# A change to a kernel

A Trainium2 kernel in raw Bass. Each change is traced through the code before it is run; then its result is given, and at the end why.

## The inputs

From the reference program:

~~~python
D_MODEL = 1024
BATCH = 1
SEQ = 256
DEPTH = 1
D_MIX = D_MODEL
D_LRU = D_MIX // 2
N_LRU_BLOCKS = 8
LRU_BLOCK = D_LRU // N_LRU_BLOCKS
CONV_WIDTH = 4
RG_C = 8.0
N_HEADS = 8
HEAD_DIM = (D_MIX - D_LRU) // N_HEADS
D_ATTN = N_HEADS * HEAD_DIM
ROT_DIM = HEAD_DIM // 4
ROPE_THETA = 500000.0
MOBA_BLOCK = 256
MOBA_TOPK = 3
Q_CHUNK = 8
MEM_LEN = 256
N_XHEADS = 4
XHEAD_DIM = D_MODEL // N_XHEADS
N_GROUPS = 4
EXPERTS_PER_GROUP = 8
N_EXPERTS = N_GROUPS * EXPERTS_PER_GROUP
EXPERT_TOPK = 2
D_FF_EXPERT = D_MODEL // 2
MOE_ROWS = 128
D_IN = 2 * D_LRU + 3 * D_ATTN
EPS = 1e-6
kernel_name = 'hymba_rglru_moba_hmoe_block'
~~~

The reference program's inputs, by name, type and shape:

~~~text
x: float32 [1, 256, 1024]
mem: float32 [1, 256, 1024]
norm_mix: float32 [1, 1024]
w_in: float32 [1, 1024, 2560]
conv_w: float32 [1, 4, 512]
conv_b: float32 [1, 512]
w_rg: float32 [1, 8, 64, 64]
b_rg: float32 [1, 512]
w_ig: float32 [1, 8, 64, 64]
b_ig: float32 [1, 512]
lru_lambda: float32 [1, 512]
norm_lru_out: float32 [1, 512]
norm_attn_out: float32 [1, 512]
w_out: float32 [1, 1024, 1024]
norm_cross: float32 [1, 1024]
norm_mem: float32 [1, 1024]
w_xq: float32 [1, 1024, 1024]
w_xkv: float32 [1, 1024, 2048]
w_xo: float32 [1, 1024, 1024]
norm_ffn: float32 [1, 1024]
w_router_group: float32 [1, 1024, 4]
b_router_group: float32 [1, 4]
w_router_expert: float32 [1, 1024, 32]
b_router_expert: float32 [1, 32]
w_gate_up: float32 [1, 32, 1024, 1024]
w_down: float32 [1, 32, 512, 1024]
norm_final: float32 [1024]
~~~

## The kernel

This version passes the check below. Parts that the changes do not touch are left out, as marked.

~~~python
from contextlib import ExitStack
import concourse.bass as bass
import numpy as np
from concourse import mybir
F32 = mybir.dt.float32
F32R = mybir.dt.float32r
I32 = mybir.dt.int32
ALU = mybir.AluOpType
ACT = mybir.ActivationFunctionType
AX = mybir.AxisListType
P = 128
D = 1024
S = 256
NH = S // P
KC = D // P
DL = 512
CT = DL // P
CONV = 4
HEADS = 8
HD = 64
HALF_ROT = 8
# ... lines 22 to 24 left out
EXPERTS = 32
PER_GROUP = EXPERTS // GROUPS
FF = 512
EPS = 1e-6
UNIT = 4096
# ... lines 30 to 32 left out
BATCHES = EXPERTS // BATCH
# ... lines 34 to 37 left out
STREAM = ["x_lru", "q", "k", "v", "g_lru", "xk0", "xk1", "out_lru", "out_attn", "xv0",
          "xq0", "xq1", "xv1", "xo0", "xo1"]
BY_COLUMNS = {"x_lru", "g_lru", "xk0", "xk1", "xq0", "xq1"}
HALVES = 2 * len(STREAM)
HALF = UNIT // 2
RAW = 4
# ... lines 44 to 50 stand in the diff
for _name, _cols in (("norm_mix", KC), ("norm_mem", KC), ("norm_cross", KC), ("norm_ffn", KC),
                     ("norm_lru_out", CT), ("norm_attn_out", CT), ("conv_b", CT), ("b_rg", CT),
                     ("b_ig", CT), ("lru_lambda", CT), ("conv_w", CONV * CT)):
    PARAMS[_name] = (sum(n for _, n in PARAMS.values()), _cols)
# ... lines 55 to 64 stand in the diff
        a, n = CONSTS[name]
        t[:, a:a + n] = value
    i = np.arange(P)
    put("ident", np.eye(P))
    put("before", i[:, None] < i[None, :])
    put("causal", np.where(np.arange(S)[None, :] - P <= i[:, None], 0.0, -BIG))
    put("ones", 1.0)
    put("iota", np.arange(EXPERTS)[None, :])
    rot = 2 * HALF_ROT
    inv_freq = np.float32(500000.0) ** (-np.arange(0, rot, 2, dtype=np.float32) / np.float32(rot))
    angle = np.arange(S, dtype=np.float32)[:, None] * inv_freq[None, :].astype(np.float32)
    for name, f in (("cos", np.cos), ("sin", np.sin)):
        put(name, f(angle).astype(np.float32).reshape(NH, P, HALF_ROT).transpose(1, 0, 2).reshape(P, -1))
    put("power", -0.5)
# ... lines 79 to 81 left out
def lay_out_dense(inputs):
    def columns(name, a):
        return np.asarray(inputs[name])[0].reshape(KC, P, -1).transpose(1, 0, 2)[:, :, a:a + 512]
    source = {"x_lru": ("w_in", 0), "g_lru": ("w_in", 512), "q": ("w_in", 1024), "k": ("w_in", 1536), "v": ("w_in", 2048),
              "xk0": ("w_xkv", 0), "xk1": ("w_xkv", 512), "xv0": ("w_xkv", 1024), "xv1": ("w_xkv", 1536),
              "xq0": ("w_xq", 0), "xq1": ("w_xq", 512), "xo0": ("w_xo", 0), "xo1": ("w_xo", 512)}
    t = np.zeros((HALVES, P, HALF), np.float32)
    for m in range(HALVES):
# ... lines 90 to 97 left out
        t[m] = block.reshape(P, HALF)
    return t
def lay_out_experts(inputs):
    gate_up = np.asarray(inputs["w_gate_up"])[0].reshape(EXPERTS, 2, CT, P, 2 * FF).transpose(0, 3, 1, 2, 4)
    down = np.asarray(inputs["w_down"])[0].reshape(EXPERTS, CT, P, 2, 512).transpose(0, 2, 3, 1, 4)
    return np.concatenate([gate_up.reshape(EXPERTS, P, 2 * UNIT), down.reshape(EXPERTS, P, UNIT)], axis=2)
def lay_out_late(inputs):
# ... lines 105 to 107 left out
    for n, name in enumerate(("w_rg", "w_ig")):
        w = np.asarray(inputs[name])[0]
        for b in range(w.shape[0]):
            r = HD * (b % 2)
            blocks[r:r + HD, n, b // 2, r:r + HD] = w[b]
    return np.concatenate([router.reshape(KC, P, N_ROUTES).transpose(1, 0, 2).reshape(P, -1),
                           np.broadcast_to(bias, (P, N_ROUTES)), blocks.reshape(P, -1)], axis=1)
# ... lines 115 to 122 stand in the diff
JOBS += [(f"gl{c}", 1) for c in range(2)]
JOBS += [("s0e", 1), ("s0o", 1)] + [(f"s1{c}", 1) for c in range(4)]
JOBS += [(f"xk{c}", 1) for c in range(4)]
JOBS += [(f"Tp{c}", 1) for c in range(6)]
JOBS += [(f"out{c}", 1) for c in (0, 1)] + [(f"pv{c}", 2) for c in range(2)]
JOBS += [(f"out{c}", 1) for c in (4, 5)] + [("ss", 1)] + [(f"out{c}", 1) for c in (2, 3, 6, 7)]
JOBS += [(f"Th{c}", 2) for c in (0, 1)] + [(f"xv{c}", 1) for c in (0, 1)] + [(f"Th{c}", 2) for c in (2, 3)]
JOBS += [(f"xq{c}", 1) for c in range(4)] + [("xv2", 1)]
JOBS += [(f"xs{c}", 2) for c in range(4)] + [("xv3", 1)]
JOBS += [(f"Txp{c}", 1) for c in range(4)]
JOBS += [(f"xpv{c}", 2) for c in range(4)]
JOBS += [(f"xo{c}", 1) for c in range(4)]
JOBS += [("Tf0", 1), ("Tf1", 1), ("Tf2", 1), ("route0", 1), ("rank0", 1), ("route1", 1), ("Tf3", 1), ("Tf4", 1), ("rank1", 1),
         ("over", 1)]
# ... lines 137 to 148 stand in the diff
    FILLS[_name], FREED_AFTER[_name] = _fills[_b], _reads[_b]
READS_IN_A = list(_reads)
def block_kernel(nc, x, mem, dense, w_expert, norm_final, early, late, out):
    with ExitStack() as ctx:
        def sb(name, shape, dt=F32):
            return ctx.enter_context(nc.sbuf_tensor(name, shape, dt))[:]
        def sem(name):
            return ctx.enter_context(nc.semaphore(name))
        with (nc.sbuf_tensor("landing", [P, 2 * UNIT], F32) as landing,
              nc.sbuf_tensor("split_w", [P, 3 * UNIT], F32R) as split_w,
              nc.sbuf_tensor("split_act", [P, 2 * UNIT], F32R) as split_act,
              nc.sbuf_tensor("work", [P, 4 * UNIT], F32) as work):
            landing, split_w, split_act, work = landing[:], split_w[:], split_act[:], work[:]
        ring = sb("ring", [P, UNITS * UNIT])
        ctab = sb("ctab", [P, N_CONSTS + N_PARAMS])
        after_routing = sb("after_routing", [P, D])
        latetab = after_routing[:, 0:(KC + 1) * N_ROUTES]
        res = sb("res", [P, NH, D])
        xg = sb("xg", [P, KC, P])
# ... lines 168 to 178 left out
        stat = sb("stat", [P, 64])
# ... lines 180 to 185 left out
        def scratch(u, off, n):
            return work[:, (u - 7) * UNIT + off:(u - 7) * UNIT + off + n]
        def spare(u, off, n):
            return ring[:, u * UNIT + off:u * UNIT + off + n]
        def const(name):
            a, n = CONSTS[name]
            return ctab[:, a:a + n]
        def param(name, c=None):
            a, n = PARAMS[name][0] + N_CONSTS, PARAMS[name][1]
            return ctab[:, a:a + n] if c is None else ctab[:, a + c:a + c + 1]
        def bank(b):
            return psum[:, b, :]
        def pb(job):
            return bank(BANK_OF[job])
        ident, ones, iota = const("ident"), const("ones"), const("iota")
        cos = const("cos").rearrange("p (h r) -> p h r", h=NH)
        sin = const("sin").rearrange("p (h r) -> p h r", h=NH)
        def tiles(ap, c=CT):
            return ap.rearrange("p (c t) -> p c t", c=c)
        xc = tiles(scratch(7, 0, 1024))
# ... lines 206 to 218 stand in the diff
        memraw = tiles(scratch(10, 0, 2048), NH)
        v = tiles(scratch(10, 0, 1024), NH)
        p0 = tiles(scratch(10, 1024, 1024), HEADS)
        xv = tiles(scratch(10, 0, 2048), NH)
        p1 = tiles(scratch(10, 2048, 2048), HEADS)
        xqT = tiles(scratch(10, 2048, 2048), KC)
        pTa = tiles(scratch(9, 2048, 2048), HEADS)
        pTb = tiles(scratch(8, 2064, 1024), HEADS)
        rope = scratch(10, 1024, 1024).rearrange("p (k n) -> p k n", k=4)
        xp = scratch(9, 2048, 2048).rearrange("p (h n k) -> p h n k", h=NH, n=XH)
        xpT = scratch(9, 0, 2048).rearrange("p (m n q) -> p m n q", m=NH, n=XH)
        sq = small[:, 0:D]
        xT = [tiles(t) for t in (xg.rearrange("p c t -> p (c t)"), ybuf)]
        bd = tiles(ybuf, 2 * CT)
        router = latetab[:, 0:KC * N_ROUTES].rearrange("p (c n) -> p c n", c=KC)
        route_bias = latetab[:, KC * N_ROUTES:]
        def pair(src, off, c):
            return tuple(src[:, off + HALF * part:off + HALF * part + HALF].rearrange("p (c t) -> p c t", c=c)
                         for part in range(2))
        def slot(m, c):
            return pair(split_w, UNIT * (m % SLOTS_W), c)
        xs_ = pair(split_act, 0, KC)
        ys_ = xs_
        hs_ = xs_
        ms_ = pair(split_act, UNIT, KC)
        def raw(m, c):
            return landing[:, HALF * (m % RAW):HALF * (m % RAW) + HALF].rearrange("p (c t) -> p c t", c=c)
        def chunks_of(m):
            return KC if STREAM[m // 2] in BY_COLUMNS else CT
        def rt(n, m=EXPERTS):
# ... lines 249 to 253 left out
        def half_source(m):
            return dense[m].rearrange("p (c n) -> p c n", c=chunks_of(m))
        loaded = [[sem(f"loaded{u}_{side}") for side in range(2)] for u in range(UNITS)]
        whole_loaded = [sem(f"whole_loaded{j}") for j in range(BATCH)]
        filled = [sem(f"filled{b}") for b in range(BANKS)]
# ... lines 259 to 265 stand in the diff
        router_loaded, bd_loaded = sem("router_loaded"), sem("bd_loaded")
        zeroed = sem("zeroed")
        dve_step, act_step, pool_step = sem("dve_step"), sem("act_step"), sem("pool_step")
        sumsq, meansq, rstd = sem("sumsq"), sem("meansq"), sem("rstd")
        late_sumsq = sem("late_sumsq")
        sub_rstd = sem("sub_rstd")
        normed_act, normed_dve = sem("normed_act"), sem("normed_dve")
# ... lines 273 to 311 left out
        SS, MS, RS = 0, 16, 32
# ... lines 313 to 318 left out
        def await_fill(eng, job):
            eng.wait_ge(filled[BANK_OF[job]], FILLS[job])
        def await_read(eng, job):
            eng.wait_ge(freed[BANK_OF[job]], FREED_AFTER[job])
        def await_first_read(eng, job):
            eng.wait_ge(freed[BANK_OF[job]], FREED_BEFORE[job] + 1)
        def await_split(eng, m):
            eng.wait_ge(w_lo, m + 1)
        def await_half_used(eng, m):
            if LAST_JOB[m]:
                await_fill(eng, LAST_JOB[m])
            else:
                eng.wait_ge(half_used, sum(j is None for j in LAST_JOB[:m + 1]))
        block = ctx.enter_context(nc.Block())
        @block.sync
        def _(sp):
            def load_expert(e, j, part, sides=range(2)):
                u = EXPERT_UNITS[j][part]
                for side in sides:
                    n = slice(HALF * side, HALF * side + HALF)
                    sp.dma_start(unit(u)[:, n], w_expert[e][:, UNIT * part:UNIT * part + UNIT][:, n]
                                 ).then_inc(loaded[u][side], 16)
            def load_part(e, j, part):
                u = EXPERT_UNITS[j][part]
                sp.dma_start(unit(u), w_expert[e][:, UNIT * part:UNIT * part + UNIT]).then_inc(loaded[u][1], 16)
# ... lines 344 to 346 left out
            def load_whole(e, j):
                u = EXPERT_UNITS[j][0]
                sp.dma_start(ring[:, u * UNIT:(u + 3) * UNIT], w_expert[e]).then_inc(whole_loaded[j], 16)
            def load_half(m):
                if m >= RAW:
                    await_split(sp, m - RAW)
# ... lines 353 to 367 stand in the diff
                if m == MIXER_DONE_AT:
                    await_fill(sp, "out7")
                    load_unit(7)
                    load_unit(8)
                load_half(m)
            await_split(sp, HALVES - 4)
            load_unit(1, (0,))
            await_fill(sp, "xs3")
            load_unit(10, (1,))
            for c in range(4):
                await_fill(sp, f"Txp{c}")
            load_unit(9, (1,))
            await_fill(sp, "xv3")
            load_unit(6)
            await_split(sp, HALVES - 3)
            load_unit(1, (1,))
            await_fill(sp, "xpv3")
            load_unit(10, (0,))
            load_unit(9, (0,))
            for side in range(2):
                await_split(sp, HALVES - 2 + side)
                load_unit(0, (side,))
            await_half_used(sp, HALVES - 3)
            load_unit(2)
            await_half_used(sp, HALVES - 2)
            load_unit(3)
            await_half_used(sp, HALVES - 1)
            load_unit(4)
            load_unit(5)
            for h in range(NH):
                await_read(sp, f"route{h}")
            sp.dma_start(gain_final, norm_final.partition_broadcast(P)).then_inc(gain_loaded, 16)
            def refill_gate_up(g, j, by_sides):
                for part in range(2):
                    sp.wait_ge(gu_used, 4 * BATCH * g + (4 * (j - BATCH) + 2 * part + 2))
# ... lines 403 to 406 left out
            def refill_down(g, j, by_sides):
                sp.wait_ge(y_done, 2 * BATCH * g + (2 * (j - BATCH) + 2))
# ... lines 409 to 422 left out
            with sp.Fori(2, BATCHES - 1) as g:
                for j in range(BATCH):
                    sp.wait_ge(y_done, 2 * BATCH * g + (2 * (j - BATCH) + 2))
                    load_whole(BATCH * g + j, j)
            refill(BATCHES - 1, True)
            await_read(sp, "over")
            over = sp.value_load(flag[0:1, 0:1])
            with sp.If(over > 0):
                sp.wait_ge(scattered, 2 * NH * BATCHES)
                with sp.Fori(0, EXPERTS) as e:
                    sp.wait_ge(ov_added, NH * e + 1)
                    sp.dma_start(ring[:, 0:3 * UNIT], w_expert[e]).then_inc(ov_loaded, 16)
            sp.wait_ge(final_act, 1)
            sp.wait_ge(final_dve, 1)
            sp.dma_start(out_d[:, 0], fin[:, 0]).then_inc(stored, 16)
            sp.wait_ge(stored, 16 * NH)
        @block.tensor
        def _(pe):
            mm, tr = nc.tensor.matmul, nc.tensor.transpose
            def begin(job):
                if FREED_BEFORE[job]:
                    pe.wait_ge(freed[BANK_OF[job]], FREED_BEFORE[job])
                return pb(job)
            def end(ins, job):
                ins.then_inc(filled[BANK_OF[job]], 1)
            def turn(prefix, src, cs=range(4)):
                for c in cs:
                    b = begin(f"{prefix}{c}")
                    for k in range(2):
                        for h in range(NH):
                            i = tr(b[:, 256 * k + P * h:256 * k + P * h + P],
                                   src[:, h, (2 * c + k) * P:(2 * c + k + 1) * P], ident)
                    end(i, f"{prefix}{c}")
            def channels(m, job, src, turned=None):
                await_split(pe, m)
                w = slot(m, KC)
                b = begin(job)
                for c in range(2):
# ... lines 461 to 468 stand in the diff
                end(i, job)
            def tokens(m, jobs, src, k0, first=True, last=True, turned=None, halves=range(NH)):
                await_split(pe, m)
                w = slot(m, CT)
                for h in halves:
                    b = begin(jobs[h]) if first else pb(jobs[h])
                    for k in range(CT):
                        if turned and h == 0 and k % 2 == 0:
                            await_read(pe, f"{turned}{(k0 + k) // 2}")
                        for n, (t, a) in enumerate(((1, 0), (0, 1), (0, 0))):
                            i = mm(b, src[t][:, k0 + k, P * h:P * h + P], w[a][:, k, :],
                                   start=first and k == 0 and n == 0, stop=last and k == CT - 1 and n == 2)
                    if last:
                        end(i, jobs[h])
                if not last and halves[-1] == NH - 1:
                    i.then_inc(half_used, 1)
# ... lines 485 to 500 stand in the diff
            for n, gate in enumerate(("rg", "ig")):
                for c in range(2):
                    b = begin(f"{gate}{c}")
                    for k in range(2):
                        i = mm(b[:, 256 * k:256 * k + 256], bd[:, CT * n + 2 * c + k, :], xc[:, 2 * c + k, :],
                               start=True, stop=True)
                    end(i, f"{gate}{c}")
            tokens_whole(6, ["v0", "v1"], xs_)
            pe.wait_ge(rope_done, 1)
            turn("Tqk", qk)
            channels(8, "gl0", xs_)
            channels(9, "gl1", xs_)
            for c in range(4):
                await_read(pe, f"Tqk{c}")
            def score(n, tok, keys, out_ap):
                r = slice(HD * (n % 2), HD * (n % 2) + HD)
                return mm(out_ap, qkT[r, n // 2, tok], qkT[r, CT + n // 2, keys], start=True, stop=True)
            for job in ("s0e", "s0o"):
                begin(job)
            for n in range(HEADS):
                job = ("s0e", "s0o")[n % 2]
                i = score(n, slice(0, P), slice(0, P), pb(job)[:, P * (n // 2):P * (n // 2) + P])
# ... lines 523 to 645 left out
            await_read(pe, "xo2")
# ... lines 647 to 652 left out
            await_read(pe, "Tf2")
# ... lines 654 to 660 left out
            await_read(pe, "xo3")
# ... lines 662 to 683 left out
            def scatter(g, cb, halves):
                pe.wait_ge(y_act, 2 * BATCH * g + (2 * BATCH + cb - 1))
                pe.wait_ge(y_dve, 2 * BATCH * g + (2 * BATCH + cb - 1))
                for h in halves:
                    mm(bank(ACC_BANKS[2 * h + cb]), give[:, P * h:P * h + P], ybuf[:, 512 * cb:512 * cb + 512],
                       start=False, stop=True, skip_group_check=True).then_inc(scattered, 1)
# ... lines 690 to 736 left out
            def turn_hidden(g, j):
                pe.wait_ge(hid_ready, BATCH * g + (j + 1))
                tr(bank(HY)[:, 256:256 + P], hid, ident).then_inc(hid_turned, 1)
# ... lines 740 to 780 left out
            await_y(2 * (EXPERTS - 2))
            turn_hidden(g, 2)
            gate_up(g, 3, 2)
            pe.wait_ge(hidT_ready, EXPERTS - 1)
            turn_hidden(g, 3)
            turn_over(4)
            pe.wait_ge(hidT_ready, EXPERTS)
# ... lines 788 to 790 left out
            await_y(2 * (EXPERTS - 1) - 1)
# ... lines 792 to 799 left out
            with pe.If(over > 0):
# ... lines 801 to 808 left out
                mm(bank(GATHER)[0:1, 0:1], ident[0:1, 0:1], ident[0:1, 0:1], start=True, stop=True).then_inc(ov_added, 1)
# ... lines 810 to 834 left out
        def _(act):
# ... lines 836 to 840 left out
            def copy(dst, src, scale=1.0, bias=0.0):
                return nc.scalar.activation(dst, src, ACT.Identity, scale=scale, bias=bias)
            def release(ins, job):
                ins.then_inc(freed[BANK_OF[job]], 1)
            def split_hi(m):
                act.wait_ge(raw_loaded[m % RAW], 16 * (m // RAW + 1))
                if m >= SLOTS_W:
                    await_half_used(act, m - SLOTS_W)
                copy(slot(m, chunks_of(m))[0], raw(m, chunks_of(m))).then_inc(w_hi, 1)
            def sum_squares(src, stage, halves=range(NH)):
                for h in halves:
                    col = SS + 2 * (stage - 1) + h
                    nc.scalar.activation(sq, src[:, h], ACT.Square, accum_out=stat[:, col:col + 1]
                                         ).then_inc(sumsq, 1)
                    act.wait_ge(sumsq, 2 * (stage - 1) + h + 1)
            def scale_half(stage, src, dst):
                act.wait_ge(rstd, stage)
                col = RS + 2 * (stage - 1) + 1
                copy(dst[:, 1], src[:, 1], stat[:, col:col + 1]).then_inc(normed_act, 1)
            def turned_hi(prefix, dst, gain, cs=range(4)):
                for c in cs:
                    await_fill(act, f"{prefix}{c}")
                    for k in range(2):
# ... lines 864 to 899 stand in the diff
                    await_fill(act, f"{gate}{c}")
                    for k in range(2):
                        t = 2 * c + k
                        release(nc.scalar.activation(dst[:, t], pb(f"{gate}{c}")[:, 256 * k:256 * k + 256], ACT.Tanh,
                                                     scale=0.5, bias=lru[:, 4 * n + t:4 * n + t + 1]), f"{gate}{c}")
            for c in range(2):
                await_read(act, f"rg{c}")
            for t in range(CT):
                i = nc.scalar.activation(decay[:, t], gate_r[:, t], ACT.Exp, scale=lru[:, 28 + t:29 + t],
                                         bias=lru[:, 28 + t:29 + t])
            i.then_inc(decay_ready, 1)
            for t in range(CT):
                i = nc.scalar.activation(gate_r[:, t], gate_r[:, t], ACT.Tanh, scale=lru[:, 8 + t:9 + t],
                                         bias=lru[:, 8 + t:9 + t])
            i.then_inc(t2_ready, 1)
            act.wait_ge(t2_ready, 1)
            nc.scalar.activation(root, gate_r, ACT.Sqrt, scale=0.25).then_inc(root_ready, 1)
# ... lines 917 to 929 stand in the diff
                    i = nc.scalar.activation(p[:, n], p[:, n], ACT.Exp, bias=soft[:, 8 * h + n:8 * h + n + 1],
                                             accum_out=soft[:, 16 + 8 * h + n:17 + 8 * h + n])
                i.then_inc(sexp, 1)
                if h == 0:
                    split_hi(13)
            act.wait_ge(gelu_arg, 1)
            nc.scalar.activation(gate_i, gate_r, ACT.Tanh, scale=GELU_IN).then_inc(gelu_tanh, 1)
            plain("xk0", xkT[:, 0:2])
            split_hi(14)
            act.wait_ge(ylru_ready, 1)
            for t in range(CT):
                i = copy(ys_[0][:, t], ylru[:, t], param("norm_lru_out", t))
            i.then_inc(ylru_hi, 1)
            nc.scalar.activation(sqT[:, 0:CT], ylru, ACT.Square).then_inc(ylru_squared, 1)
            plain("xk2", xkT[:, 4:6])
            for c in (0, 2):
                plain(f"Tp{c}", pTa[:, 2 * c:2 * c + 2])
            plain("Tp4", pTb[:, 0:4], 4)
            split_hi(15)
            split_hi(16)
            for c in range(2):
                await_fill(act, f"pv{c}")
# ... lines 952 to 973 left out
            for h in range(NH):
                for c in range(2):
                    job = f"xs{2 * h + c}"
                    act.wait_ge(xmax, 2 * h + c + 1)
                    for k in range(2):
                        n = 2 * c + k
                        i = nc.scalar.activation(xp[:, h, n], pb(job)[:, 256 * k:256 * k + 256], ACT.Exp,
                                                 scale=soft[:, 48 + h:49 + h], bias=soft[:, 32 + 4 * h + n:33 + 4 * h + n],
# ... lines 982 to 991 left out
            def turned_tokens(c):
                await_fill(act, f"Tf{c}")
# ... lines 994 to 997 left out
            def late_squares(h, cb):
# ... lines 999 to 1002 left out
                nc.scalar.activation(bank(scratch_bank), res[:, h, 512 * cb:512 * cb + 512], ACT.Square,
                                     accum_out=stat[:, LATE_SS + n:LATE_SS + n + 1]).then_inc(late_sumsq, 1)
# ... lines 1005 to 1010 left out
            await_fill(act, "Tf3")
# ... lines 1012 to 1019 left out
            def hidden(g, j):
# ... lines 1021 to 1024 left out
                if j == 0:
                    act.wait_ge(turned, g + 1)
                    copy(give, bank(HY)[:, 0:S]).then_inc(give_ready, 1)
                act.wait_ge(hid_turned, n)
                copy(hidTs[j % 2], bank(HY)[:, 256:256 + P]).then_inc(hidT_ready, 1)
# ... lines 1030 to 1050 left out
            with act.If(over > 0):
                with act.Fori(0, EXPERTS) as e:
                    for h in range(NH):
                        n = NH * e + (h + 1)
                        act.wait_ge(ov_gu, n)
                        nc.scalar.activation(ov_th, bank(4), ACT.Tanh, scale=0.5).then_inc(ov_tanh, 1)
                        act.wait_ge(ov_hidT_done, n)
                        copy(ov_ht, bank(HY)).then_inc(ov_hidT, 1)
                act.wait_ge(ov_added, NH * EXPERTS + 1)
            for cb in range(2):
                for h in range(NH):
                    act.wait_ge(scattered, 2 * NH * (BATCHES - 1) + 2 * cb + h + 1)
                    col = SS + FINAL + 2 * cb + h
                    nc.scalar.activation(final_squares[:, 0:512], bank(ACC_BANKS[2 * h + cb]), ACT.Square,
                                         accum_out=stat[:, col:col + 1]).then_inc(final_sq, 1)
                    act.wait_ge(final_sq, 2 * cb + h + 1)
            for h in range(NH):
                act.wait_ge(final_gain, h + 1)
                act.wait_ge(final_rstd, h + 1)
                copy(fin[:, h, 0:512], fin[:, h, 0:512], stat[:, RS + FINAL + h:RS + FINAL + h + 1]).then_inc(final_act, 1)
# ... lines 1071 to 1074 left out
        def _(pool):
            nc.gpsimd.memset(xlp[:, :, 0:CONV - 1], 0.0).then_inc(zeroed, 1)
            pool.wait_ge(early_loaded, 16)
            def power(col, n, done):
                nc.gpsimd.tensor_tensor(stat[:, RS + col:RS + col + n], stat[:, MS + col:MS + col + n],
                                        const("power")[:, 0:n], ALU.pow).then_inc(done, 1)
# ... lines 1081 to 1091 stand in the diff
            nc.gpsimd.tensor_tensor(gate_r, gx, gx, ALU.mult).then_inc(pool_step, 1)
            pool.wait_ge(pool_step, 1)
            nc.gpsimd.tensor_scalar(gate_r, gate_r, GELU_CUBE, 1.0, ALU.mult, ALU.add).then_inc(pool_step, 1)
            pool.wait_ge(pool_step, 2)
            nc.gpsimd.tensor_tensor(gate_r, gate_r, gx, ALU.mult).then_inc(gelu_arg, 1)
# ... lines 1097 to 1107 left out
            power(SUB, 4, sub_rstd)
            pool.wait_ge(meansq, 3)
            power(4, 2, rstd)
# ... lines 1111 to 1117 left out
        def _(dve):
# ... lines 1119 to 1124 left out
            def release(ins, job):
                ins.then_inc(freed[BANK_OF[job]], 1)
# ... lines 1127 to 1129 left out
            def split_lo(m):
                dve.wait_ge(w_hi, m + 1)
                hi, lo = slot(m, chunks_of(m))
                V.tensor_tensor(lo, raw(m, chunks_of(m)), hi.bitcast(F32), ALU.subtract).then_inc(w_lo, 1)
            def mean_squares(stage):
                dve.wait_ge(sumsq, 2 * stage)
                mean(2 * (stage - 1), 2, D).then_inc(meansq, 1)
            def scale_half(stage, src, dst):
                dve.wait_ge(rstd, stage)
                col = RS + 2 * (stage - 1)
                V.tensor_scalar(dst[:, 0], src[:, 0], stat[:, col:col + 1], None, ALU.mult).then_inc(normed_dve, 1)
            def rest(dst, src, gain, hi):
                return V.scalar_tensor_tensor(dst, src, gain, hi.bitcast(F32), ALU.mult, ALU.subtract)
            def turned_lo(prefix, dst, gain, cs=range(4)):
                for c in cs:
                    await_first_read(dve, f"{prefix}{c}")
                    for k in range(2):
                        t = 2 * c + k
                        i = rest(dst[1][:, t], pb(f"{prefix}{c}")[:, 256 * k:256 * k + 256], param(gain, t), dst[0][:, t])
                    release(i, f"{prefix}{c}")
            def plain(job, dst, c=2):
# ... lines 1151 to 1169 stand in the diff
            link(V.reciprocal(s, s))
            link(V.tensor_tensor(s, s, z, ALU.mult))
            link(V.tensor_tensor(s2, s, s, ALU.mult))
            link(V.tensor_scalar(ser, s2, 1.0 / 17, 1.0 / 15, ALU.mult, ALU.add))
            for odd in (13, 11, 9, 7, 5, 3, 1):
                link(V.tensor_tensor(ser, ser, s2, ALU.mult))
                link(V.tensor_scalar(ser, ser, 1.0 / odd, None, ALU.add))
            link(V.tensor_tensor(ser, ser, s, ALU.mult))
            link(V.tensor_scalar(s2, param("lru_lambda"), -1.0, 0.0, ALU.mult, ALU.max))
            link(V.scalar_tensor_tensor(s, ser, 2.0, s2, ALU.mult, ALU.add))
            link(V.tensor_scalar(lru[:, 8:12], s, 8.0 / 4, None, ALU.mult))
# ... lines 1181 to 1188 stand in the diff
            dve.wait_ge(zeroed, 1)
            conv_w, _ = PARAMS["conv_w"]
            conv_w += N_CONSTS
            for w in range(CONV):
                for t in range(CT):
                    tap = ctab[:, conv_w + CT * w + t:conv_w + CT * w + t + 1]
                    src = xlp[:, t, w:w + S]
                    if w == 0:
                        i = V.tensor_scalar(xc[:, t], src, tap, param("conv_b", t), ALU.mult, ALU.add)
                    else:
                        i = V.scalar_tensor_tensor(xc[:, t], src, tap, xc[:, t], ALU.mult, ALU.add)
                if w < CONV - 1:
                    link(i)
            i.then_inc(conv_done, 1)
            split_lo(5)
# ... lines 1204 to 1209 stand in the diff
            for h in range(NH):
                heads = qk[:, h].rearrange("p (n d) -> p n d", n=2 * HEADS)
                x1, x2 = heads[:, :, 0:HALF_ROT], heads[:, :, HALF_ROT:2 * HALF_ROT]
                shape = [P, 2 * HEADS, HALF_ROT]
                c_, s_ = cos[:, h].unsqueeze(1).to_broadcast(shape), sin[:, h].unsqueeze(1).to_broadcast(shape)
# ... lines 1215 to 1219 left out
                V.tensor_tensor(x1, t[0], t[1], ALU.subtract)
# ... lines 1221 to 1225 left out
            split_lo(8)
            split_lo(9)
            dve.wait_ge(decay_ready, 1)
            dve.wait_ge(root_ready, 1)
            link(V.scalar_tensor_tensor(root, decay, 1.0, root, ALU.add, ALU.mult))
            link(V.tensor_tensor(root, root, gate_i, ALU.mult))
            for c in (1, 3):
# ... lines 1233 to 1238 stand in the diff
            for job, par in (("s0e", 0), ("s0o", 1)):
                await_fill(dve, job)
                release(V.scalar_tensor_tensor(p0[:, par::2], pb(job).rearrange("p (n k) -> p n k", n=4), HD ** -0.5,
                                               const("causal")[:, P:S].unsqueeze(1).to_broadcast([P, 4, P]),
                                               ALU.mult, ALU.add), job)
# ... lines 1244 to 1246 left out
            for c in range(4):
                await_fill(dve, f"s1{c}")
                first = 4 * (c // 2) + c % 2
                release(V.scalar_tensor_tensor(p1[:, first:first + 3:2],
                                               pb(f"s1{c}").rearrange("p (n k) -> p n k", n=2), HD ** -0.5,
                                               const("causal").unsqueeze(1).to_broadcast([P, 2, S]),
# ... lines 1253 to 1256 left out
            split_lo(12)
            split_lo(13)
# ... lines 1259 to 1289 left out
            await_fill(dve, "ss")
# ... lines 1291 to 1293 left out
            def add_out(cb, part):
                for h in range(NH):
                    job = f"out{4 * cb + 2 * part + h}"
                    await_fill(dve, job)
# ... lines 1298 to 1314 left out
            dve.wait_ge(rstd, 3)
            V.tensor_scalar(soft[:, 48:50], stat[:, RS + 4:RS + 6], XHD ** -0.5, None, ALU.mult).then_inc(xscale, 1)
# ... lines 1317 to 1324 left out
            for h in range(NH):
                for c in range(2):
                    job, col = f"xs{2 * h + c}", 32 + 4 * h + 2 * c
                    await_fill(dve, job)
# ... lines 1329 to 1333 left out
            for h in range(NH):
# ... lines 1335 to 1338 left out
                V.tensor_tensor(xp[:, h], xp[:, h], r.unsqueeze(2).to_broadcast([P, XH, S]), ALU.mult).then_inc(xnorm, 1)
# ... lines 1340 to 1349 left out
            def add_xo(job, cb, h):
                await_fill(dve, job)
                o = res[:, h, 512 * cb:512 * cb + 512]
                release(V.tensor_tensor(o, pb(job), o, ALU.add), job)
            def late_tokens(job, k, n, h):
                await_fill(dve, job)
# ... lines 1356 to 1364 left out
            def take_logits(h):
                dve.wait_ge(rstd, 4 + h)
                await_fill(dve, f"route{h}")
# ... lines 1368 to 1374 left out
            await_fill(dve, "Tf1")
            for k in range(2):
                i = V.tensor_scalar(xT[0][:, 2 + k], pb("Tf1")[:, 256 * k:256 * k + 256], param("norm_ffn", 2 + k), None,
                                    ALU.mult)
# ... lines 1379 to 1387 left out
            def first_of_max(*searches):
# ... lines 1389 to 1401 left out
                for stage in range(5):
                    for n, search in enumerate(searches):
                        if stage:
                            dve.wait_ge(dve_step, last + len(searches) * (stage - 1) + n + 1)
                        operate(stage, *search).then_inc(dve_step, 1)
# ... lines 1407 to 1426 left out
            def place(h):
                await_fill(dve, f"rank{h}")
# ... lines 1429 to 1470 left out
            await_fill(dve, "over")
# ... lines 1472 to 1517 left out
            with dve.If(many > 0):
# ... lines 1519 to 1543 left out
                dve.wait_ge(ov_added, NH * EXPERTS + 1)
# ... lines 1545 to 1552 left out
            for h in range(NH):
                dve.wait_ge(final_sq, 3 + h)
                col = MS + FINAL + h
                V.scalar_tensor_tensor(stat[:, col:col + 1], stat[:, SS + FINAL + 2 + h:SS + FINAL + 3 + h], 1.0 / D,
                                       stat[:, col:col + 1], ALU.mult, ALU.add).then_inc(final_ms, 1)
# ... lines 1558 to 1578 left out
~~~

## The check

Each version is built for the chip and then run in the instruction-level simulator with its race detector on. The run must end, and the outputs must be finite and agree with the reference within bounds. A version can fail by a data race, a semaphore race, a deadlock, NaN or inf, wrong values, a read of memory that it has not written, or a refusal by the build. The simulator fills memory that was never written with NaN and refuses most reads of bytes that still belong to an earlier tile.

## Change 1, to the kernel above

~~~diff
--- before.py
+++ after.py
@@ -44,7 +44,7 @@
 UNIT_11_AT = 14
 MIXER_DONE_AT = 24
 SLOTS_W = 3
-LAST_JOB = ["xl0", "xl1", None, "q1", None, "k1", None, "v1", "gl0", "gl1", "xk0", "xk1", "xk2", "xk3",
+LAST_JOB = [None, "xl1", None, "q1", None, "k1", None, "v1", "gl0", "gl1", "xk0", "xk1", "xk2", "xk3",
             "out1", "out5", "out3", "out7", None, "xv1", "xq0", "xq1", "xq2", "xq3", None, "xv3",
             None, "xo1", None, "xo3"]
 PARAMS = {}
@@ -55,10 +55,11 @@
 N_PARAMS = sum(n for _, n in PARAMS.values())
 N_ROUTES = GROUPS + EXPERTS
 CONSTS = {}
-for _name, _cols in (("ident", P), ("before", P), ("causal", S), ("ones", P), ("iota", EXPERTS),
-                     ("cos", NH * HALF_ROT), ("sin", NH * HALF_ROT), ("power", 4)):
+for _name, _cols in (("before", P), ("causal", S), ("ones", P), ("iota", EXPERTS),
+                     ("cos", NH * HALF_ROT), ("sin", NH * HALF_ROT), ("power", 4), ("ident", P)):
     CONSTS[_name] = (sum(n for _, n in CONSTS.values()), _cols)
 N_CONSTS = sum(n for _, n in CONSTS.values())
+FIRST = CONSTS["ident"][0]
 def constants():
     t = np.zeros((P, N_CONSTS), np.float32)
     def put(name, value):
@@ -115,8 +116,10 @@
 JOBS = []
 JOBS += [(f"Tx{c}", 2) for c in range(4)]
 JOBS += [(f"xl{c}", 1) for c in range(2)]
+JOBS += [("rows", 1)]
+JOBS += [(f"q{h}", 1) for h in range(2)]
 JOBS += [(f"Tm{c}", 2) for c in range(4)]
-JOBS += [(f"q{h}", 1) for h in range(2)] + [(f"k{h}", 1) for h in range(2)]
+JOBS += [(f"k{h}", 1) for h in range(2)]
 JOBS += [(f"rg{c}", 2) for c in range(2)] + [(f"ig{c}", 2) for c in range(2)]
 JOBS += [(f"v{h}", 1) for h in range(2)]
 JOBS += [(f"Tqk{c}", 1) for c in range(4)]
@@ -137,12 +140,14 @@
 BANKS = 8
 OVER = 384
 ACC_BANKS = (0, 1, 2, 3)
-LATE = {"xo0": 6, "xo1": 7, "xo2": 4, "xo3": 5, "Tf0": 6, "Tf1": 7, "Tf2": 4, "Tf3": 5, "Tf4": 4,
+LATE = {"rows": 0, "xo0": 6, "xo1": 7, "xo2": 4, "xo3": 5, "Tf0": 6, "Tf1": 7, "Tf2": 4, "Tf3": 5, "Tf4": 4,
         "route0": 6, "route1": 7, "rank0": 6, "rank1": 5, "over": 6}
 BANK_OF, FILLS, FREED_BEFORE, FREED_AFTER = {}, {}, {}, {}
 _fills, _reads = [0] * BANKS, [0] * BANKS
-for _n, (_name, _parts) in enumerate(JOBS):
+_n = 0
+for _name, _parts in JOBS:
     _b = LATE.get(_name, _n % BANKS)
+    _n += _name != "rows"
     BANK_OF[_name], FREED_BEFORE[_name] = _b, _reads[_b]
     _fills[_b] += 1
     _reads[_b] += _parts
@@ -206,13 +211,14 @@
         gate_r = tiles(scratch(7, 1024, 1024))
         gate_i = tiles(scratch(7, 2048, 1024))
         gx = tiles(scratch(7, 3072, 1024))
-        xtok = tiles(scratch(7, 0, 2048), NH)
         sqT = tiles(scratch(7, 1024, 2048), KC)
         PAD = S + CONV - 1
         xlp = tiles(scratch(8, 0, CT * PAD))
         root = tiles(scratch(8, 1040, 1024))
         ylru = root
         decay = tiles(scratch(8, 2064, 1024))
+        rstd_rows = scratch(8, 3088, S)
+        rstd_diag = scratch(8, 3344, S)
         qk = tiles(scratch(9, 0, 2048), NH)
         xkT = tiles(scratch(9, 0, 2048), KC)
         qkT = tiles(scratch(9, 2048, 2048), 2 * CT)
@@ -259,7 +265,8 @@
         freed = [sem(f"freed{b}") for b in range(BANKS)]
         raw_loaded = [sem(f"raw_loaded{r}") for r in range(RAW)]
         w_hi, w_lo = sem("w_hi"), sem("w_lo")
-        w_lo_first = sem("w_lo_first")
+        raw_first, w_hi_first, w_lo_first = sem("raw_first"), sem("w_hi_first"), sem("w_lo_first")
+        first_loaded, diag_ready = sem("first_loaded"), sem("diag_ready")
         half_used = sem("half_used")
         x_loaded = [sem(f"x_loaded{h}") for h in range(NH)]
         mem_loaded, early_loaded = sem("mem_loaded"), sem("early_loaded")
@@ -353,15 +360,15 @@
                 sp.dma_start(raw(m, chunks_of(m)), half_source(m)).then_inc(raw_loaded[m % RAW], 16)
             for h in range(NH):
                 sp.dma_start(res[:, h], x_in[:, h]).then_inc(x_loaded[h], 16)
-            sp.dma_start(ctab, early).then_inc(early_loaded, 16)
-            load_half(0)
+            sp.dma_start(landing[:, 0:HALF // 2], dense[0][:, 0:HALF // 2]).then_inc(raw_first, 16)
+            sp.dma_start(landing[:, HALF // 2:HALF], dense[0][:, HALF // 2:]).then_inc(raw_loaded[0], 16)
             load_half(1)
+            sp.dma_start(ctab[:, 0:FIRST], early[:, 0:FIRST]).then_inc(early_loaded, 16)
+            load_half(2)
             sp.dma_start(memraw, mem_in).then_inc(mem_loaded, 16)
-            load_half(2)
             sp.dma_start(bd.rearrange("p c n -> p (c n)"), late[:, (KC + 1) * N_ROUTES:]).then_inc(bd_loaded, 16)
             load_half(3)
             sp.dma_start(latetab, late[:, 0:(KC + 1) * N_ROUTES]).then_inc(router_loaded, 16)
-            sp.wait_ge(w_lo_first, 1)
             for m in range(4, HALVES):
                 if m == UNIT_11_AT:
                     load_unit(11)
@@ -461,8 +468,6 @@
                     for k in range(KC):
                         if turned and c == 0 and k % 2 == 0:
                             await_read(pe, f"{turned}{k // 2}")
-                        if m == 0 and c == 0 and k == CT:
-                            pe.wait_ge(w_lo_first, 1)
                         for n, (a, t) in enumerate(((1, 0), (0, 1), (0, 0))):
                             i = mm(b[:, 256 * c:256 * c + 256], w[a][:, k, P * c:P * c + P], src[t][:, k, :],
                                    start=k == 0 and n == 0, stop=k == KC - 1 and n == 2)
@@ -485,16 +490,40 @@
             def tokens_whole(m, jobs, src, turned=None):
                 tokens(m, jobs, src, 0, last=False, turned=turned)
                 tokens(m + 1, jobs, src, CT, first=False, turned=turned)
+            pe.wait_ge(first_loaded, 16)
+            for h in range(NH):
+                pe.wait_ge(x_loaded[h], 16)
+                for c in range(4):
+                    for k in range(2):
+                        i = tr(pb(f"Tx{c}")[:, 256 * k + P * h:256 * k + P * h + P],
+                               res[:, h, (2 * c + k) * P:(2 * c + k + 1) * P], ident)
+                    if h:
+                        end(i, f"Tx{c}")
+            for c in range(2):
+                begin(f"xl{c}")
+            pe.wait_ge(w_lo_first, 1)
+            for m, k0 in ((0, 0), (0, CT), (1, 0)):
+                w = slot(m, KC)
+                if m or k0:
+                    await_split(pe, m)
+                for c in range(2):
+                    for k in range(k0, KC if m else k0 + CT):
+                        if m == 0 and c == 0 and k % 2 == 0:
+                            await_read(pe, f"Tx{k // 2}")
+                        for n, (a, t) in enumerate(((1, 0), (0, 1), (0, 0))):
+                            i = mm(pb(f"xl{c}")[:, 256 * m:256 * m + 256], w[a][:, k, P * c:P * c + P], xs_[t][:, k, :],
+                                   start=k == 0 and n == 0, stop=k == KC - 1 and n == 2)
+                    if m:
+                        end(i, f"xl{c}")
+                if m == 0 and k0:
+                    i.then_inc(half_used, 1)
             pe.wait_ge(early_loaded, 16)
+            pe.wait_ge(diag_ready, 1)
+            end(mm(begin("rows")[:, 0:S], ones, rstd_diag, start=True, stop=True), "rows")
+            tokens_whole(2, ["q0", "q1"], xs_)
             pe.wait_ge(normed_act, 1)
             pe.wait_ge(normed_dve, 1)
-            turn("Tx", xtok)
-            channels(0, "xl0", xs_, "Tx")
-            channels(1, "xl1", xs_)
-            pe.wait_ge(normed_act, 2)
-            pe.wait_ge(normed_dve, 2)
             turn("Tm", memraw)
-            tokens_whole(2, ["q0", "q1"], xs_)
             tokens_whole(4, ["k0", "k1"], xs_)
             pe.wait_ge(bd_loaded, 16)
             pe.wait_ge(conv_done, 1)
@@ -864,36 +893,44 @@
                         i = copy(dst[0][:, 2 * c + k], pb(f"{prefix}{c}")[:, 256 * k:256 * k + 256],
                                  param(gain, 2 * c + k))
                     release(i, f"{prefix}{c}")
-            def plain(job, dst, c=2):
+            def plain(job, dst, c=2, scale=1.0):
                 await_fill(act, job)
                 src = pb(job).rearrange("p (c t) -> p c t", c=c) if c else pb(job)
-                release(copy(dst, src), job)
-            for h in range(NH):
-                act.wait_ge(x_loaded[h], 16)
-                sum_squares(res, 1, (h,))
-            scale_half(1, res, xtok)
-            split_hi(0)
-            act.wait_ge(early_loaded, 16)
-            turned_hi("Tx", xs_, "norm_mix")
+                release(copy(dst, src, scale), job)
+            nc.scalar.dma_start(ctab[:, FIRST:], early[:, FIRST:]).then_inc(first_loaded, 16)
+            act.wait_ge(x_loaded[0], 16)
+            sum_squares(res, 1, (0,))
+            act.wait_ge(first_loaded, 16)
+            turned_hi("Tx", xs_, "norm_mix", (0,))
+            hi = slot(0, KC)[0]
+            act.wait_ge(raw_first, 16)
+            copy(hi[:, 0:CT], raw(0, KC)[:, 0:CT]).then_inc(w_hi_first, 1)
+            turned_hi("Tx", xs_, "norm_mix", (1,))
+            act.wait_ge(raw_loaded[0], 16)
+            copy(hi[:, CT:], raw(0, KC)[:, CT:]).then_inc(w_hi, 1)
+            turned_hi("Tx", xs_, "norm_mix", (2, 3))
+            act.wait_ge(x_loaded[1], 16)
+            sum_squares(res, 1, (1,))
             split_hi(1)
+            split_hi(2)
             act.wait_ge(lambda_abs, 1)
             nc.scalar.activation(lru[:, 12:16], lru[:, 12:16], ACT.Exp, scale=-1.0).then_inc(lambda_exp, 1)
-            split_hi(2)
             act.wait_ge(mem_loaded, 16)
             sum_squares(memraw, 2)
+            await_fill(act, "rows")
+            release(copy(rstd_rows, pb("rows")[:, 0:S]), "rows")
             scale_half(2, memraw, memraw)
             split_hi(3)
-            plain("xl0", xlp[:, 0:2, CONV - 1:])
             split_hi(4)
             split_hi(5)
             turned_hi("Tm", ms_, "norm_mem")
             split_hi(6)
             for h in range(NH):
-                plain(f"q{h}", qk[:, h, 0:512], None)
+                plain(f"q{h}", qk[:, h, 0:512], None, stat[:, RS + h:RS + h + 1])
             split_hi(7)
             split_hi(8)
             for h in range(NH):
-                plain(f"k{h}", qk[:, h, 512:], None)
+                plain(f"k{h}", qk[:, h, 512:], None, stat[:, RS + h:RS + h + 1])
             act.wait_ge(lru_params, 1)
             for n, (gate, dst) in enumerate((("rg", gate_r), ("ig", gate_i))):
                 for c in range(2):
@@ -917,13 +954,11 @@
             split_hi(9)
             split_hi(10)
             for h in range(NH):
-                plain(f"v{h}", v[:, h], None)
+                plain(f"v{h}", v[:, h], None, stat[:, RS + h:RS + h + 1])
             for c in (0, 2):
                 plain(f"Tqk{c}", qkT[:, 2 * c:2 * c + 2])
             split_hi(11)
-            plain("gl0", gx[:, 0:2])
             split_hi(12)
-            plain("gl1", gx[:, 2:4])
             for h, p in enumerate((p0, p1)):
                 act.wait_ge(smax, h + 1)
                 for n in range(HEADS):
@@ -1081,11 +1116,6 @@
             for stage in (1, 2):
                 pool.wait_ge(meansq, stage)
                 power(2 * (stage - 1), 2, rstd)
-                if stage == 1:
-                    pool.wait_ge(w_hi, 1)
-                    hi, lo = slot(0, KC)
-                    nc.gpsimd.tensor_tensor(lo[:, CT:], raw(0, KC)[:, CT:], hi[:, CT:].bitcast(F32), ALU.subtract
-                                            ).then_inc(w_lo_first, 1)
             pool.wait_ge(root_ready, 1)
             for c in range(2):
                 await_read(pool, f"gl{c}")
@@ -1151,19 +1181,34 @@
                 await_fill(dve, job)
                 src = pb(job).rearrange("p (c t) -> p c t", c=c) if c else pb(job)
                 release(V.tensor_copy(dst, src), job)
+            dve.wait_ge(first_loaded, 16)
+            turned_lo("Tx", xs_, "norm_mix", (0, 1))
+            hi, lo = slot(0, KC)
+            dve.wait_ge(w_hi_first, 1)
+            V.tensor_tensor(lo[:, 0:CT], raw(0, KC)[:, 0:CT], hi[:, 0:CT].bitcast(F32), ALU.subtract).then_inc(w_lo_first, 1)
+            turned_lo("Tx", xs_, "norm_mix", (2,))
+            dve.wait_ge(w_hi, 1)
+            V.tensor_tensor(lo[:, CT:], raw(0, KC)[:, CT:], hi[:, CT:].bitcast(F32), ALU.subtract).then_inc(w_lo, 1)
+            turned_lo("Tx", xs_, "norm_mix", (3,))
             mean_squares(1)
-            scale_half(1, res, xtok)
-            dve.wait_ge(w_hi, 1)
-            hi, lo = slot(0, KC)
-            V.tensor_tensor(lo[:, 0:CT], raw(0, KC)[:, 0:CT], hi[:, 0:CT].bitcast(F32), ALU.subtract).then_inc(w_lo, 1)
-            dve.wait_ge(early_loaded, 16)
-            turned_lo("Tx", xs_, "norm_mix")
             split_lo(1)
             V.scalar_tensor_tensor(lru[:, 12:16], param("lru_lambda"), -1.0, param("lru_lambda"), ALU.mult, ALU.max
                                    ).then_inc(lambda_abs, 1)
+            dve.wait_ge(rstd, 1)
+            for h in range(NH):
+                i = V.tensor_scalar(rstd_diag[:, P * h:P * h + P], ident, stat[:, RS + h:RS + h + 1], None, ALU.mult)
+            i.then_inc(diag_ready, 1)
             split_lo(2)
             mean_squares(2)
+            def times_rstd(job, dst):
+                await_fill(dve, job)
+                release(V.tensor_tensor(dst, pb(job).rearrange("p (c t) -> p c t", c=2),
+                                        rstd_rows.unsqueeze(1).to_broadcast([P, 2, S]), ALU.mult), job)
             scale_half(2, memraw, memraw)
+            await_read(dve, "rows")
+            times_rstd("xl0", xlp[:, 0::2, CONV - 1:])
+            times_rstd("xl1", xlp[:, 1::2, CONV - 1:])
+            split_lo(3)
             dve.wait_ge(lambda_exp, 1)
             z, s, s2, ser = lru[:, 12:16], lru[:, 16:20], lru[:, 20:24], lru[:, 24:28]
             link(V.tensor_scalar(s, z, 2.0, None, ALU.add))
@@ -1181,8 +1226,6 @@
             link(V.tensor_scalar(lru[:, 28:32], s, -8.0 / 2, None, ALU.mult))
             link(V.tensor_scalar(lru[:, 0:4], param("b_rg"), 0.5, None, ALU.mult))
             V.tensor_scalar(lru[:, 4:8], param("b_ig"), 0.5, None, ALU.mult).then_inc(lru_params, 1)
-            split_lo(3)
-            plain("xl1", xlp[:, 2:4, CONV - 1:])
             split_lo(4)
             await_read(dve, "xl0")
             await_read(dve, "xl1")
@@ -1204,6 +1247,7 @@
             turned_lo("Tm", ms_, "norm_mem")
             split_lo(6)
             split_lo(7)
+            dve.wait_ge(early_loaded, 16)
             for name in ("q", "k"):
                 for h in range(NH):
                     await_read(dve, f"{name}{h}")
@@ -1233,6 +1277,8 @@
                 plain(f"Tqk{c}", qkT[:, 2 * c:2 * c + 2])
             split_lo(10)
             split_lo(11)
+            times_rstd("gl0", gx[:, 0:2])
+            times_rstd("gl1", gx[:, 2:4])
             for t in range(CT):
                 i = V.tensor_tensor_scan(xc[:, t], decay[:, t], root[:, t], 0.0, ALU.mult, ALU.add)
             i.then_inc(scanned, 1)
~~~

### Trace

1. The hunks, in order.
- `LAST_JOB[0]` goes from "xl0" to None, so slot 0's release counts on `half_used`.
- "ident" moves to the end of `CONSTS`, and `FIRST` marks its column.
- `JOBS` gains "rows", and q moves before Tm.
- "rows" gets bank 0 and does not advance `_n`.
- `xtok` goes; `rstd_rows` and `rstd_diag` appear in scratch 8.
- New semaphores: `raw_first`, `w_hi_first`, `first_loaded`, `diag_ready`.
- SP loads half 0 in two pieces and `ctab[:, 0:FIRST]`; its `w_lo_first` wait goes.
- PE transposes raw `res`, forms xl in three passes, then "rows", q, Tm and k.
- ACT loads `ctab[:, FIRST:]`, reorders its splits, and scales q, k and v.
- Pool loses its share of half 0.
- DVE does both lo pieces, the diagonal and `times_rstd` for xl and gl.

2. Banks. Tx0..3 take 0..3 and xl0, xl1 take 4, 5. "rows" takes 0 with `FREED_BEFORE` 2 and `FREED_AFTER` 3. Then q0, q1 take 6, 7 (n = 6, 7), Tm0..3 take 0..3 (n = 8..11), and k0, k1 take 4, 5. Next is n = 14, so rg0 is in bank 6, as before with 4+2+4+2+2 = 14 jobs. Tm0 begins at freed[0] >= 3, which is after the read of "rows".

3. Are constants read before they land? ACT's DMA covers ident and all parameters, since ident is the last constant. PE waits `first_loaded` 16 before its first transpose; ACT and DVE wait it before `param`. Pool's power column lies below `FIRST`, and Pool waits `early_loaded`. PE waits `early_loaded` before `ones`, DVE before cos, sin and causal. `put` places values through `CONSTS`, so the host table follows the reorder; lines 79 to 81 are left out.

4. Half 0. A half is 2048 columns, 8 chunks of 256, so `HALF // 2` = 1024 is chunks 0..3 = CT. ACT copies hi chunks 0..3 after `raw_first`, and chunks 4..7 after `raw_loaded[0]` >= 16. DVE writes the two lo pieces after `w_hi_first` and `w_hi` >= 1. PE takes k 0..3 after `w_lo_first`, and k 4..7 after `await_split(pe, 0)`. The split of m=4 waits `raw_loaded[0]` >= 32, still two increments because the first piece has its own semaphore. May SP overwrite raw 0 too early, now that its extra wait is gone? `load_half(4)` waits w_lo >= 1, which comes from the second lo subtraction. The first is earlier on the same strict FIFO queue, and both ACT reads precede DVE through `w_hi_first` and `w_hi`. Pool no longer reads that half, so the deleted wait guarded nothing that remains.

5. Does xl land in the right channels? PE writes bank xl{c} at columns 256*m: c=0 holds channels 0 and 2, c=1 holds 1 and 3. DVE writes `xlp[:, 0::2, CONV - 1:]` from xl0 and `xlp[:, 1::2, CONV - 1:]` from xl1, which matches.

6. Could the start flags lose a partial sum? In bank 4 the m=0 group starts at k=0, continues with k=4..7 without start, and finishes before m=1 starts at column 256. The Trainium skill's PSUM page says `first_mm` clears bits over the bank, not data, so the finished columns 0..255 survive. Bank 5 interleaves in time but is another bank.

7. Transposes. PE writes all four Tx banks for h=0, then h=1, and fills each only after h=1, so no ACT or DVE read meets a write there. hi is released by ACT (freed 1), lo by DVE (freed 2). PE waits freed 2 for Tx0, Tx1 in the first pass and Tx2, Tx3 in the second.

8. Values. `xs_` is now gain times unscaled x, so every product with w_in needs rstd once. "rows" multiplies ones by a diagonal whose column 128h+p is rstd of token 128h+p; every output partition gets that row. xl and gl multiply by it along tokens. q, k and v carry tokens on partitions and use `stat[:, RS + h]`. All five users are covered. ACT has passed `rstd` >= 2 in `scale_half(2, ...)` before q. The `times_rstd` operands are one PSUM and one SBUF tensor, which is legal.

9. Space in scratch 8: decay ends at 3088, rows occupy 3088..3343, diag 3344..3599, below 4096. The unit-8 load waits "out7", later than gl. `pTb` is 2064..3087, so no overlap.

10. Count changes. `normed_act` and `normed_dve` now receive their first increment at stage 2, and PE waits 1. `half_used` gives 1 at the end of m=0, 2 after m=2, 3 after m=4. The index sums are 1, 2, 3, in PE order.

11. Deadlock run. ACT: squares 0, Tx0, hi first, Tx1, hi second, Tx2, Tx3, squares 1, splits 1 and 2; none needs DVE. DVE: Tx lo and half 0, meansq 1, split 1, lambda_abs, then rstd 1 from Pool, whose early DMA is issued unconditionally. Then diag and split 2. PE: xl needs w_lo 2, "rows" needs diag_ready. ACT passes lambda_abs, squares mem, and reads "rows". DVE takes meansq 2, rstd 2, "rows", xl0, xl1, and split 3, whose hi needs half_used 1, already given.
ACT split 4 needs xl1 filled; split 5 needs half_used 2, from q with w_lo 3. q1's m=3 needs w_lo 4. Tm needs both normed halves, already passed. k needs w_lo 5 and 6, which DVE does before Tm's lo. Split 7 needs half_used 3 and split 8 needs k1. No ring closes.

12. gl on DVE. split 11's hi waits the fill of gl0, for which PE needs w_lo 9; DVE did split 8 and 9 earlier. gl0 and gl1 then each release once, and Pool's `await_read` of both precedes its read of gx. DVE reaches s0e afterwards, and ACT's exponent waits smax, so nothing feeds back.

13. Same-engine link: conv reads xlp after `await_read` of xl0 and xl1. Between ACT and DVE: DVE reads `rstd_rows` after freed[0] >= 3. `res` is rewritten only after out fills, behind PE's transposes.

14. Weighing: no fault is established. The riskiest new access is the reload of raw 0 without the removed wait; `load_half(4)` behind w_lo >= 1, raised by DVE's second subtraction, closes it. The forecast is a pass, with some doubt for unseen uses of `xtok` or the counts.

Verdict before the run: it passes the check (chance of passing: 86 in 100).

### Result

The version passed the check.

## Why change 1 passed

A near version was refused by the build:

~~~text
AssertionError: I-3211: 2 semaphore updates (rows_ready, freed0) on one instruction; bass accepts 1. The compiler would reject freed0. Put freed0 on a later instruction.
  line 1620, in kernel: block_kernel(nc, *args)
  line 861, in block_kernel: @block.scalar
  line 919, in _: release(copy(rstd_rows, pb("rows")[:, 0:S]).then_inc(rows_ready, 1), "rows")
  line 871, in release: ins.then_inc(freed[BANK_OF[job]], 1)
~~~

From that version to this one (the hunks that bear on the fault; one other is left out):

~~~diff
--- before.py
+++ after.py
@@ -267,5 +267,5 @@
         w_hi, w_lo = sem("w_hi"), sem("w_lo")
         raw_first, w_hi_first, w_lo_first = sem("raw_first"), sem("w_hi_first"), sem("w_lo_first")
-        first_loaded, diag_ready, rows_ready = sem("first_loaded"), sem("diag_ready"), sem("rows_ready")
+        first_loaded, diag_ready = sem("first_loaded"), sem("diag_ready")
         half_used = sem("half_used")
         x_loaded = [sem(f"x_loaded{h}") for h in range(NH)]
@@ -500,20 +500,22 @@
                     if h:
                         end(i, f"Tx{c}")
-            w = slot(0, KC)
-            b = begin("xl0")
-            for k0 in (0, CT):
-                if k0:
-                    await_split(pe, 0)
-                else:
-                    pe.wait_ge(w_lo_first, 1)
+            for c in range(2):
+                begin(f"xl{c}")
+            pe.wait_ge(w_lo_first, 1)
+            for m, k0 in ((0, 0), (0, CT), (1, 0)):
+                w = slot(m, KC)
+                if m or k0:
+                    await_split(pe, m)
                 for c in range(2):
-                    for k in range(k0, k0 + CT):
-                        if c == 0 and k % 2 == 0:
+                    for k in range(k0, KC if m else k0 + CT):
+                        if m == 0 and c == 0 and k % 2 == 0:
                             await_read(pe, f"Tx{k // 2}")
                         for n, (a, t) in enumerate(((1, 0), (0, 1), (0, 0))):
-                            i = mm(b[:, 256 * c:256 * c + 256], w[a][:, k, P * c:P * c + P], xs_[t][:, k, :],
-                                   start=k == 0 and n == 0, stop=k == KC - 1 and n == 2, skip_group_check=True)
-            end(i, "xl0")
-            channels(1, "xl1", xs_)
+                            i = mm(pb(f"xl{c}")[:, 256 * m:256 * m + 256], w[a][:, k, P * c:P * c + P], xs_[t][:, k, :],
+                                   start=k == 0 and n == 0, stop=k == KC - 1 and n == 2)
+                    if m:
+                        end(i, f"xl{c}")
+                if m == 0 and k0:
+                    i.then_inc(half_used, 1)
             pe.wait_ge(early_loaded, 16)
             pe.wait_ge(diag_ready, 1)
@@ -917,5 +919,5 @@
             sum_squares(memraw, 2)
             await_fill(act, "rows")
-            release(copy(rstd_rows, pb("rows")[:, 0:S]).then_inc(rows_ready, 1), "rows")
+            release(copy(rstd_rows, pb("rows")[:, 0:S]), "rows")
             scale_half(2, memraw, memraw)
             split_hi(3)
@@ -1204,7 +1206,7 @@
                                         rstd_rows.unsqueeze(1).to_broadcast([P, 2, S]), ALU.mult), job)
             scale_half(2, memraw, memraw)
-            dve.wait_ge(rows_ready, 1)
-            times_rstd("xl0", xlp[:, 0:2, CONV - 1:])
-            times_rstd("xl1", xlp[:, 2:4, CONV - 1:])
+            await_read(dve, "rows")
+            times_rstd("xl0", xlp[:, 0::2, CONV - 1:])
+            times_rstd("xl1", xlp[:, 1::2, CONV - 1:])
             split_lo(3)
             dve.wait_ge(lambda_exp, 1)
~~~

The near version was refused because one instruction carried two semaphore updates: `copy(rstd_rows, ...)` took `.then_inc(rows_ready, 1)`, and `release` then added `freed[BANK_OF[job]]`, which is `freed0`. The rule is the message's: bass accepts 1 update on an instruction such as this copy.

Here `release(copy(rstd_rows, pb("rows")[:, 0:S]), "rows")` raises only `freed0`, and `await_read(dve, "rows")` waits for it. The count is exact: Tx0 contributes 2 reads of bank 0 and "rows" 1, so the wait is for 3. `times_rstd` therefore reads `rstd_rows` after ACT has written it. The PE loop keeps to one update as well: `end` runs only for m=1, and the `half_used` increment only for m=0 with k0=4.

The PE loop is the other delicate place. The near version put both c groups in xl0's bank, open at once under `skip_group_check=True`. By the PSUM page of the Trainium skill, the start of c=1 clears the bits of the whole bank, so c=0 at k=4 would overwrite its partial sum (not run: the build stopped first). Here `pb(f"xl{c}")` gives each c its own bank, and m=0 is finished before m=1 starts at column 256.

On a chip. No chip run of this version is shown, and a pass in the simulator leaves that open.

The trace in hindsight. The forecast was right. Step 13 names the deciding wait: `rstd_rows` is read after freed[0] >= 3, recounted as 2 from Tx0 plus 1 from "rows". Step 6 closes the accumulation risk by the order in bank 4 and the separate bank 5. The trace does not test how many semaphore updates each instruction carries, the point on which the near version was refused. Step 13's claim that `res` is rewritten only after the out fills rests partly on left-out lines of `add_out`. The pass settles step 14's doubt about unseen uses of `xtok` or the counts, for this run in the simulator.

To carry over. When a copy out of PSUM gains a new consumer on another engine, check that its instruction still carries a single semaphore update and that the consumer's wait on the bank's release count includes that copy. When an accumulation is cut into passes, check that no second group starts in the same bank and quadrant while the first is open.
